# A change to a kernel

A Trainium2 kernel in Tile. Each change is traced through the code before it is run; then its result is given, and at the end why.

## The reference

~~~python
import jax, jax.numpy as jnp
from jax import lax
import numpy as np
D_MODEL = 1024
BATCH = 1
SEQ = 1024
DEPTH = 1
DEC_BATCH = 8
DEC_SEQ = 8
PAST_LEN = 8192
PAGE_SIZE = 128
N_META = 16
D_CONV = D_MODEL
D_POOL = D_MODEL
CONV_WIDTH = 31
POOL_WINDOWS = (2, 4, 8, 16)
N_POOL_GROUPS = len(POOL_WINDOWS)
POOL_GROUP = D_POOL // N_POOL_GROUPS
POOL_MAX = max(POOL_WINDOWS)
CONV_BUF = CONV_WIDTH - 1
POOL_BUF = POOL_MAX - 1
RMS_EPS = 1e-6
LN_EPS = 1e-5
SPLITS = (D_CONV, D_CONV, D_CONV, D_POOL, D_POOL, D_MODEL, D_MODEL)
D_IN = sum(SPLITS)
kernel_name = "gated_conformer_conv_multiscale_pool_decoder_step"
def rmsnorm(x, g):
    xf = x.astype(jnp.float32)
    y = xf * lax.rsqrt(jnp.mean(xf * xf, axis=-1, keepdims=True) + RMS_EPS)
    return (y * g.astype(jnp.float32)).astype(x.dtype)
def layernorm(x, g, b):
    xf = x.astype(jnp.float32)
    mu = jnp.mean(xf, axis=-1, keepdims=True)
    var = jnp.mean(jnp.square(xf - mu), axis=-1, keepdims=True)
    y = (xf - mu) * lax.rsqrt(var + LN_EPS)
    return (y * g.astype(jnp.float32) + b.astype(jnp.float32)).astype(x.dtype)
def causal_depthwise_conv(u, buf, w, b):
    ext = jnp.concatenate([buf.astype(u.dtype), u], axis=1)
    y = lax.conv_general_dilated(ext, w[:, None, :].astype(u.dtype), window_strides=(1,), padding='VALID',
                                 dimension_numbers=('NWC', 'WIO', 'NWC'), feature_group_count=u.shape[-1])
    return y + b.astype(u.dtype), ext[:, -CONV_BUF:]
def multiscale_pool(u, buf, start_pos):
    T = u.shape[1]
    ext = jnp.concatenate([buf.astype(u.dtype), u], axis=1)
    cs = jnp.cumsum(ext.astype(jnp.float32), axis=1)
    cs = jnp.pad(cs, ((0, 0), (1, 0), (0, 0)))
    hi = cs[:, POOL_BUF + 1:POOL_BUF + 1 + T]
    pos = start_pos + jnp.arange(T)
    outs = []
    for g, w in enumerate(POOL_WINDOWS):
        sl = slice(g * POOL_GROUP, (g + 1) * POOL_GROUP)
        lo = cs[:, POOL_BUF + 1 - w:POOL_BUF + 1 - w + T, sl]
        cnt = jnp.minimum(w, pos + 1).astype(jnp.float32)[None, :, None]
        outs.append((hi[..., sl] - lo) / cnt)
    mean = jnp.concatenate(outs, axis=-1)
    return (mean - u.astype(jnp.float32)).astype(u.dtype), ext[:, -POOL_BUF:]
def mixer_layer(x, buf_conv, buf_pool, start_pos, norm_g, w_in, conv_w, conv_b, ln_g, ln_b,
                w_conv_out, w_pool_mix, pool_scale, w_pool_out, w_out):
    h = rmsnorm(x, norm_g)
    z = jnp.einsum('btd,de->bte', h, w_in)
    idx = np.cumsum(SPLITS)[:-1].tolist()
    a_val, a_gate, a_silu, p_in, p_silu, g_a, g_b = jnp.split(z, idx, axis=-1)
    u = a_val * jax.nn.sigmoid(a_gate)
    c, new_conv = causal_depthwise_conv(u, buf_conv, conv_w, conv_b)
    c = jax.nn.silu(layernorm(c, ln_g, ln_b)) * jax.nn.silu(a_silu)
    br_a = jnp.einsum('btc,cd->btd', c, w_conv_out)
    pooled, new_pool = multiscale_pool(p_in, buf_pool, start_pos)
    B_, T_ = pooled.shape[:2]
    pg = pooled.reshape(B_, T_, N_POOL_GROUPS, POOL_GROUP)
    q = jnp.einsum('btgc,gce->btge', pg, w_pool_mix).reshape(B_, T_, D_POOL)
    q = q * pool_scale * jax.nn.silu(p_silu)
    br_b = jnp.einsum('btc,cd->btd', q, w_pool_out)
    merged = jax.nn.sigmoid(g_a) * br_a + jax.nn.sigmoid(g_b) * br_b
    return x + jnp.einsum('btd,de->bte', merged, w_out), new_conv, new_pool
def run_trunk(x, bufs_conv, bufs_pool, start_pos, norm_g, w_in, conv_w, conv_b, ln_g, ln_b,
              w_conv_out, w_pool_mix, pool_scale, w_pool_out, w_out, final_g):
    new_c, new_p = [], []
    for l in range(DEPTH):
        x, nc, npool = mixer_layer(x, bufs_conv[l], bufs_pool[l], start_pos, norm_g[l], w_in[l], conv_w[l],
                                   conv_b[l], ln_g[l], ln_b[l], w_conv_out[l], w_pool_mix[l], pool_scale[l],
                                   w_pool_out[l], w_out[l])
        new_c.append(nc)
        new_p.append(npool)
    return rmsnorm(x, final_g), jnp.stack(new_c), jnp.stack(new_p)
def setup_inputs(seed: int = 0) -> dict:
    key = jax.random.key(seed)
    ks = jax.random.split(key, 20)
    f32 = jnp.float32
    nrm = lambda k, s, sc: jax.random.normal(k, s, f32) * sc
    return {
        'x_prompt': nrm(ks[0], (BATCH, SEQ, D_MODEL), 1.0),
        'x_sample': nrm(ks[1], (DEC_BATCH, DEC_SEQ, D_MODEL), 1.0),
        'state_conv': nrm(ks[2], (DEPTH, DEC_BATCH, CONV_BUF, D_CONV), 0.5),
        'state_pool': nrm(ks[3], (DEPTH, DEC_BATCH, POOL_BUF, D_POOL), 1.0),
        'meta_tokens': nrm(ks[4], (N_META, D_MODEL), 1.0),
        'norm_g': 1.0 + nrm(ks[5], (DEPTH, D_MODEL), 0.1),
        'w_in': nrm(ks[6], (DEPTH, D_MODEL, D_IN), D_MODEL ** -0.5),
        'conv_w': nrm(ks[7], (DEPTH, CONV_WIDTH, D_CONV), CONV_WIDTH ** -0.5),
        'conv_b': nrm(ks[8], (DEPTH, D_CONV), 0.01),
        'ln_g': 1.0 + nrm(ks[9], (DEPTH, D_CONV), 0.1),
        'ln_b': nrm(ks[10], (DEPTH, D_CONV), 0.01),
        'w_conv_out': nrm(ks[11], (DEPTH, D_CONV, D_MODEL), D_CONV ** -0.5),
        'w_pool_mix': nrm(ks[12], (DEPTH, N_POOL_GROUPS, POOL_GROUP, POOL_GROUP), POOL_GROUP ** -0.5),
        'pool_scale': 1.0 + nrm(ks[13], (DEPTH, D_POOL), 0.1),
        'w_pool_out': nrm(ks[14], (DEPTH, D_POOL, D_MODEL), D_POOL ** -0.5),
        'w_out': nrm(ks[15], (DEPTH, D_MODEL, D_MODEL), D_MODEL ** -0.5),
        'final_g': 1.0 + nrm(ks[16], (D_MODEL,), 0.1),
    }
def reference(x_prompt, x_sample, state_conv, state_pool, meta_tokens, norm_g, w_in, conv_w, conv_b,
              ln_g, ln_b, w_conv_out, w_pool_mix, pool_scale, w_pool_out, w_out, final_g):
    B = x_prompt.shape[0]
    meta = jnp.broadcast_to(meta_tokens.astype(x_prompt.dtype)[None], (B, N_META, D_MODEL))
    xp = jnp.concatenate([meta, x_prompt], axis=1)
    zc = jnp.zeros((DEPTH, B, CONV_BUF, D_CONV), x_prompt.dtype)
    zp = jnp.zeros((DEPTH, B, POOL_BUF, D_POOL), x_prompt.dtype)
    yp, new_state_conv_prompt, new_state_pool_prompt = run_trunk(
        xp, zc, zp, 0, norm_g, w_in, conv_w, conv_b, ln_g, ln_b, w_conv_out, w_pool_mix,
        pool_scale, w_pool_out, w_out, final_g)
    y_prompt = yp[:, N_META:]
    y_sample, new_state_conv_sample, new_state_pool_sample = run_trunk(
        x_sample, state_conv, state_pool, PAST_LEN, norm_g, w_in, conv_w, conv_b, ln_g, ln_b,
        w_conv_out, w_pool_mix, pool_scale, w_pool_out, w_out, final_g)
    return (y_prompt, y_sample, new_state_conv_prompt, new_state_pool_prompt,
            new_state_conv_sample, new_state_pool_sample)
_drawn_inputs = setup_inputs
def setup_inputs(seed=0):
    import zlib
    import numpy as np
    out = dict(_drawn_inputs(seed))
    spreads = {}
    factors = {'conv_b': 8.0, 'ln_b': 30.904}
    for name, (base, spread) in spreads.items():
        noise = np.random.default_rng([zlib.crc32(name.encode()), seed]).standard_normal(out[name].shape)
        drawn = base * np.exp(spread * noise) if base else spread * noise
        out[name] = __import__('jax').numpy.asarray(drawn.astype(out[name].dtype))
    for name, factor in factors.items():
        out[name] = (out[name] * factor).astype(out[name].dtype)
    return out
~~~

## The kernel

This version passes the check below. Parts that the changes do not touch are left out, as marked.

~~~python
from collections import deque
from contextlib import ExitStack
import concourse.bass as bass
import concourse.tile as tile
from concourse import mybir
from concourse._compat import with_exitstack
F32 = mybir.dt.float32
F32R = mybir.dt.float32r
AF = mybir.ActivationFunctionType
ALU = mybir.AluOpType
AX = mybir.AxisListType
P = 128
D = 1024
NK = D // P
NQ = NK // 2
META = 16
SEQ = 1024
TP = META + SEQ
DB, DS = 8, 8
TS = DB * DS
TALL = TP + TS
N1 = TALL // 3
T2 = TALL - META
CW = 31
CB = CW - 1
PB = 15
HM, HP, HS = META // 2, SEQ // 2, TS // 2
HT = HM + HP + HS
H2 = HP + HS
UNITS1 = ((0, HT // 2), (HT // 2, HT))
UNITS2 = ((HM, HM + H2 // 2), (HM + H2 // 2, HT))
UNITS3 = ((0, H2 // 2), (H2 // 2, H2))
ES = CB + DS
PS = PB + DS
WINDOWS = (2, 4, 8, 16)
RMS_EPS = 1e-6
LN_EPS = 1e-5
NSLOT, NWS, NOP, NZ = 34, 10, 6, 11
WARM = 8
NX = 6
BLOCKS = "g0 v0 p6 p7 g1 v1"
ORDER = "g1 v1 g2 v2 g3 v3 q0 q1 q2 q3 b0 b1 b2 b3 a0 a1 a2 a3 s0 s1 s2 s3"
LEAD_LOAD, LEAD_SUM, LEAD_SPLIT = 8, 5, 4
T_PRODUCT = 3.0
ON_DVE = ("q4",)
def t_op(n):
    return 0.22 + n / 960
VG, GG, SG, PG, PSG, GAG, GBG = (8 * i for i in range(7))
OFF_NG, OFF_CB, OFF_LG, OFF_LB, OFF_PS, OFF_CW = 0, 8, 16, 24, 32, 40
NPAR = 40 + NK * CW
# ... lines 51 to 72 left out
):
    nc = tc.nc
    act, dve, pe, pool, sp = nc.scalar, nc.vector, nc.tensor, nc.gpsimd, nc.sync
    const = ctx.enter_context(tc.tile_pool(name="const", bufs=1))
    wp = ctx.enter_context(tc.tile_pool(name="wp", bufs=1))
    sl = ctx.enter_context(tc.tile_pool(name="sl", bufs=NSLOT))
    sm = ctx.enter_context(tc.tile_pool(name="sm", bufs=2))
    dram = ctx.enter_context(tc.tile_pool(name="dram", bufs=1, space=bass.MemoryType.DRAM))
    ps2 = ctx.enter_context(tc.tile_pool(name="ps2", bufs=4, space=bass.MemoryType.PSUM))
    def slot(name, shape=(T2,), dt=F32):
        return sl.tile([P, *shape], dt, tag="slot", name=name, bufs=NSLOT)
    def bank2(name):
        return ps2.tile([P, 2, 512], F32, tag="bank2", name=name, bufs=4)
    ctx.enter_context(tc.manual_schedule(engines={e.engine for e in (act, dve, pe, pool, sp)}))
    pv = const.tile([P, NPAR], F32, name="pv")
    ones32 = slot("ones32", (P,))
    ones = const.tile([P, P], F32R, name="ones")
    pool.memset(ones32, 1.0 / D)
    pool.tensor_copy(ones, ones32)
    def col(off, i):
        return pv[:, off + i : off + i + 1]
    def split(dst_h, dst_l, src):
        act.copy(dst_h, src)
        dve.tensor_tensor(dst_l, src, dst_h.bitcast(F32), ALU.subtract)
    def split_dma(dst_h, dst_l, src):
        act.copy(dst_h, src)
        act.mul(dst_l, dst_h.bitcast(F32), -1.0)
        pool.dma_start(out=dst_l, in_=src, accum_op=ALU.add)
    def half_raw(name):
        return wp.tile([P, NQ, P], F32, tag="ws", name=name, bufs=NWS)
    def op_tile(name, shape):
        return wp.tile([P, *shape], F32R, tag="wop", name=name, bufs=NOP)
    def half(name, n=HT, dt=F32):
        return wp.tile([P, n], dt, tag="z", name=name, bufs=NZ, padded_shape=[P, HT])
    def half2(name, n):
        return half(name, n).rearrange("p (a b) -> p a b", a=2)
    def v3(ap, n):
        return ap.rearrange("p (a b) -> p a b", b=n)
    def gemm(out, w, xs, units, ks, first, last):
        for k in ks:
            for i, (a, b) in enumerate(((0, 0), (0, 1), (1, 0))):
                for u, (lo, hi) in enumerate(units):
                    pe.matmul(
                        out[:, u, : hi - lo],
                        w(k, a),
                        xs(k, b)[:, lo:hi],
                        start=first and k == ks[0] and i == 0,
                        stop=last and k == ks[-1] and i == 2,
                        skip_group_check=True,
                    )
    due = []
    clock = {"pe": 0.0, "dve": 0.0, "step": 0}
    def defer(steps, run):
        due.append((clock["step"] + steps, run))
    def step(us):
        clock["step"] += 1
        clock["pe"] += us
        for x in [x for x in due if x[0] <= clock["step"]]:
            due.remove(x)
            x[1]()
    def refine(r, a, t):
        dve.tensor_tensor(t, r, r, ALU.mult)
        dve.scalar_tensor_tensor(t, t, -0.5, a, ALU.mult, ALU.mult)
        dve.scalar_tensor_tensor(r, t, 1.5, r, ALU.add, ALU.mult)
    def totals(s, n, name):
        return total_products(total_parts(s, n, name), n, name)
    def total_parts(s, n, name):
        hl = [slot(f"sum{x}_{name}", (2, n), F32R) for x in "hl"]
        split(hl[0], hl[1], s)
        return hl
# ... lines 143 to 156 left out
        act.activation(r, r, AF.Exp, scale=-0.5)
# ... lines 158 to 164 left out
    def scale_x(k, h, c):
        src = xs[k][:, h, c]
        hi, lo = xg[h][k][:, 0, c], xg[h][k][:, 1, c]
        act.mul(hi, src, col(OFF_NG, k))
        dve.scalar_tensor_tensor(lo, src, col(OFF_NG, k), hi.bitcast(F32), ALU.mult, ALU.subtract)
    warm = bank2("warm")
    for _ in range(WARM):
        pe.matmul(warm[:, 0, :P], ones32, ones32, start=True, stop=True)
    NF = 4
    d_raw = dram.tile([NK, P, 2, HT], F32, name="d_raw")
# ... lines 175 to 181 left out
    def raw_part(i, lo, hi):
        return w_raw[i][lo // NQ][:, lo % NQ : (hi - 1) % NQ + 1]
    def load_first(i, lo, hi):
        sp.dma_start(out=raw_part(i, lo, hi), in_=w_in[PG + i][:, lo:hi])
    def split_first(i, lo, hi):
        split(ws[i][0][:, lo:hi], ws[i][1][:, lo:hi], raw_part(i, lo, hi))
    def load_x(k, h, c):
        sp.dma_start(out=xs[k][:, h, c], in_=xT[k, :, h * HT + c.start : h * HT + c.stop])
# ... lines 190 to 204 left out
    def keep_raw(j, h, ps):
        z = half(f"rawp{j}{h}")
        act.copy(v3(z, HT // 2), ps[:, :, : HT // 2])
        act.dma_start(out=d_raw[j][:, h], in_=z)
    def plain(out, w, h, ks):
        gemm(
            out,
            lambda k, s: w[s][:, k],
            lambda k, s: xg[h][k][:, s],
            UNITS1,
            ks,
            ks[0] == 0,
            ks[-1] == NK - 1,
        )
# ... lines 219 to 237 left out
    def squares(ks):
        for k in ks:
            if k == 0:
                act.activation(xsum, xs[0], AF.Square)
            else:
                sq = slot(f"xsq{k}", (2, HT))
                act.activation(sq, xs[k], AF.Square)
                dve.tensor_tensor(xsum, xsum, sq, ALU.add)
# ... lines 246 to 249 left out
        ps = bank2(f"pp{i}0")
# ... lines 251 to 255 left out
    def plain1(i):
        outs[i] = bank2(f"pp{i}1")
        plain(outs[i], ws[i], 1, every)
    plain1(0)
# ... lines 260 to 262 left out
    hx = [[], []]
    def split_x(h, ks, how):
        for k in ks:
            t = slot(f"hx{h}{k}", (2, HT), F32R)
            how(t[:, 0], t[:, 1], xs[k][:, h])
            hx[h].append(t)
    def norm_x(ks):
        for k in ks:
            dve.scalar_tensor_tensor(xs[k], xs[k], col(OFF_NG, k), rms, ALU.mult, ALU.mult)
            split_x(0, (k,), split)
    plain1(1)
    keep_raw(1, 1, outs[1])
    plain1(2)
    norm_x((0,))
    keep_raw(2, 1, outs[2])
    norm_x((1, 2, 3))
    plain1(3)
    keep_raw(3, 1, outs[3])
# ... lines 281 to 283 left out
    norm_x((7,))
    split_x(1, (0, 1), split)
    plain1(5)
    keep_raw(5, 1, outs[5])
    split_x(1, (2, 3, 4, 5, 6, 7), split)
    todo = deque()
    def spend(n, count=1):
        clock["dve"] += count * t_op(n)
    def push(group, soon=False):
        todo.insert(1 if soon and todo else len(todo), deque(group))
    def fill(until=None):
        while todo and (until is None or clock["dve"] < until):
            if not todo[0]:
                todo.popleft()
                continue
            cost, run = todo[0].popleft()
            clock["dve"] += cost
            run()
    class Block:
        def __init__(self, src, name):
            self.name, self.src = name, src
        def load(self):
            self.raw = [half_raw(f"raw{b}_{self.name}") for b in range(2)]
            for b in range(2):
                sp.dma_start(out=self.raw[b], in_=self.src[:, b * NQ : (b + 1) * NQ])
        def split(self, how=split_dma):
            self.op = []
            for b in range(2):
                o = op_tile(f"w{b}_{self.name}", (2, NQ, P))
                how(o[:, 0], o[:, 1], self.raw[b])
                self.op.append(o)
        def __call__(self, k, s):
            return self.op[k // NQ][:, s, k % NQ]
    class Weights:
        def __init__(self, src, name):
            self.name = name
            a, b, c, d = (x[:, i * NQ : (i + 1) * NQ] for x in src for i in range(2))
            self.src = {"a": ("a", a), "q3": ("c", c), "q2": ("d", d), "b": ("b", b)}
            self.raw, self.op = {}, {}
        def load(self, what):
            if what in self.src:
                key, src = self.src[what]
                self.raw[key] = half_raw(f"{key}_{self.name}")
                sp.dma_start(out=self.raw[key], in_=src)
        def sum(self, what):
            sums = {"q3": (("q3", "a", "c"),), "q2": (("q1", "c", "d"), ("q2", "q1", "a")), "q4": (("q4", "q2", "b"),)}
            for key, x, y in sums.get(what, ()):
                self.raw[key] = half_raw(f"{key}_{self.name}")
                dve.tensor_tensor(self.raw[key], self.raw[x], self.raw[y], ALU.add)
                spend(512)
        def split(self, what):
            o = op_tile(f"wo{what}_{self.name}", (2, NQ, P))
            if what in ON_DVE:
                split(o[:, 0], o[:, 1], self.raw[what])
                spend(512)
            else:
                split_dma(o[:, 0], o[:, 1], self.raw[what])
            self.op[what] = o
    queue = []
    def prepare(t):
        for lead, f in (
            (LEAD_LOAD, Weights.load),
            (LEAD_SUM, Weights.sum),
            (LEAD_SPLIT, Weights.split),
        ):
            if 0 <= t + lead < len(queue):
                w, what = queue[t + lead]
                f(w, what)
    def product(out, w, t, units, first, last):
        prepare(clock["t"])
        gemm(out, lambda k, s: w[:, s, k], lambda k, s: t[k][:, s], units, tuple(range(NQ)), first, last)
        clock["t"] += 1
        step(T_PRODUCT)
    def seven(w, units, put):
        n = units[0][1] - units[0][0]
        name = w.name
        def product_of(out, what, t, first, last):
            product(out, w.op.pop(what), t_ops[t], units, first, last)
        def keep(what):
            z = half2(f"{what}_{name}", 2 * n)
            act.copy(z, x[:, :, :n])
            return z
        x = bank2(f"px_{name}")
        product_of(x, "a", "11", True, False)
        yield
        v = bank2(f"pv_{name}")
        product_of(v, "q3", "T3", True, False)
        yield
        y = bank2(f"py_{name}")
        act.copy(y[:, :, :n], x[:, :, :n])
        fill(clock["pe"])
        product_of(x, "q2", "T2", False, False)
        c2 = keep("c2")
        fill(clock["pe"])
        product_of(y, "b", "21", False, True)
        put(0, 0, y[:, :, :n])
        fill(clock["pe"])
        product_of(x, "q1", "T1", False, False)
        c4 = keep("c4")
        fill(clock["pe"])
        yield
        fill(clock["pe"] - t_op(2 * n))
        dve.scalar_tensor_tensor(c4, v[:, :, :n], -1.0, c4, ALU.mult, ALU.subtract)
        spend(2 * n)
        product_of(x, "q4", "22", False, True)
        put(0, 1, x[:, :, :n])
        yield
        fill(clock["pe"])
        product_of(v, "d", "T4", False, True)
        put(1, 1, c4)
        yield
        dve.scalar_tensor_tensor(c2, v[:, :, :n], -1.0, c2, ALU.mult, ALU.subtract)
        spend(2 * n)
        put(1, 0, c2)
        fill(clock["pe"])
    d_pool, d_q, d_sga, d_sgb, d_sa, d_c, d_tb = (
        dram.tile([NK, P, 2, H2], F32, name=f"d_{x}") for x in ("pool", "q", "sga", "sgb", "sa", "c", "tb")
    )
    st = ctx.enter_context(tc.tile_pool(name="st", bufs=2))
    def parts(z):
        return z[:, :HM], z[:, HM : HM + HP], z[:, HM + HP :]
    def parts4(z):
        return z[:, :HM], z[:, HM : HM + HP], v3(z[:, HM + HP :], DS)
    lraw = {}
    def pool_load(j):
        if j < NK:
            lraw[j] = [half(f"lraw{j}{h}") for h in range(2)]
            for h in range(2):
                sp.dma_start(out=lraw[j][h], in_=d_raw[j][:, h])
            lraw[j].append(st.tile([P, DB, PB], F32, tag="pst", name=f"pst{j}", bufs=3))
            sp.dma_start(out=lraw[j][2], in_=spool[j])
    def pool_work(j):
        w = WINDOWS[j // 2]
        cur = []
        def start():
            e = slot(f"pe{j}", (TP,))
            es = st.tile([P, DB, PS], F32, tag="pes", name=f"pes{j}", bufs=2)
            cur.extend((e, es, e, es))
            stage = lraw[j][2]
            for h in range(2):
                dst = (
                    e[:, h * HM : (h + 1) * HM],
                    e[:, META + h * HP : META + (h + 1) * HP],
                    es[:, h * DB // 2 : (h + 1) * DB // 2, PB:],
                )
                for o, r, f in zip(dst, parts4(lraw[j][h]), parts4(rms[:, h])):
                    if j < NX:
                        dve.tensor_tensor(o, r, f, ALU.mult)
                    else:
                        dve.tensor_copy(o, r)
            pool.tensor_copy(es[:, :, :PB], stage)
            pool.tensor_copy(stage, es[:, :, DS:])
            defer(2, lambda: sp.dma_start(out=o_pp[j], in_=e[:, TP - PB : TP]))
            defer(1, lambda: sp.dma_start(out=o_ps[j], in_=stage))
        def window(d):
            lo = 2 * d - 1
            s, ss = cur[2:]
            cur[2] = slot(f"pw{j}_{d}", (TP,))
            cur[3] = st.tile([P, DB, PS], F32, tag="pws", name=f"pws{j}_{d}")
            dve.tensor_tensor(cur[2][:, lo:], s[:, lo:], s[:, lo - d : TP - d], ALU.add)
            dve.tensor_tensor(cur[3][:, :, lo:], ss[:, :, lo:], ss[:, :, lo - d : PS - d], ALU.add)
        def last():
            e, es, s, ss = cur
            o = slot(f"pool{j}", (2, H2))
            dve.scalar_tensor_tensor(
                o[:, :, :HP], v3(s[:, META:], HP), 1.0 / w, v3(e[:, META:], HP), ALU.mult, ALU.subtract
            )
            for h in range(2):
                c = slice(h * DB // 2, (h + 1) * DB // 2)
                dve.scalar_tensor_tensor(
                    v3(o[:, h, HP:], DS), ss[:, c, PB:], 1.0 / w, es[:, c, PB:], ALU.mult, ALU.subtract
                )
            defer(1, lambda: sp.dma_start(out=d_pool[j], in_=o))
        work = [(0.0, lambda: pool_load(j + 1)), (2 * (t_op(HP) + 0.5), start)]
        d = 1
        while d < w:
            work.append((t_op(TP) + t_op(DB * PS), lambda d=d: window(d)))
            d *= 2
        work.append((t_op(SEQ) + t_op(TS), last))
        return work
    def flat(z):
        return z.rearrange("p a b -> p (a b)")
    def gate_pair(i, base, name, func, dst, keep=None, n=H2):
        def put(b, h, z):
            o = z
            if not b:
                o = half2(f"z{name}{i}{b}{h}", n)
            act.activation(o, z, func)
            if keep is None:
                act.dma_start(out=dst[2 * i + b][:, h], in_=flat(o))
            else:
                keep[2 * i + b, h] = flat(o)
        return [(w_in[base + 2 * i], w_in[base + 2 * i + 1], f"{name}{i}", UNITS2 if n == H2 else UNITS1, put)]
    glu_gate, pool_gate = {}, {}
    def value_pair(i):
        def put(b, h, z):
            glu(2 * i + b, h, glu_gate.pop((2 * i + b, h)), z)
            if (b, h) in ((0, 1), (1, 0)):
                Conv(2 * i + b)
        return [(w_in[VG + 2 * i], w_in[VG + 2 * i + 1], f"v{i}", UNITS1, put)]
    csum = []
    d_e = dram.tile([NK, P, CB + TP], F32, name="d_e")
    d_es = dram.tile([NK, P, DB, DS], F32, name="d_es")
    zeros = const.tile([P, CB], F32, name="zeros")
    pool.memset(zeros, 0.0)
    for i in range(NK):
        sp.dma_start(out=d_e[i][:, :CB], in_=zeros)
    class Conv:
        fetched, keep = [], False
        def __init__(self, i):
            self.i = i
            work = [(t_op(SEQ) if k else 0.75, lambda k=k: self.taps(k)) for k in range(CW)]
            work.insert(20, (0.0, self.join))
            work.insert(0, (0.0, self.sample_load))
            work += [(1.5, lambda b=b: self.sample(b)) for b in range(0, DB, 2)]
            push(work + [(0.0, self.store)])
            chunks.append(self)
            Conv.more()
        @staticmethod
        def more():
            for x in chunks:
                if len(Conv.fetched) < 2 and not hasattr(x, "e"):
                    Conv.fetched.append(x)
                    x.fetch()
        def fetch(self):
            i = self.i
            e = self.e = slot(f"ce{i}", (CB + TP,))
            sp.dma_start(out=e, in_=d_e[i])
            defer(3, lambda: sp.dma_start(out=o_cp[i], in_=e[:, TP : TP + CB]))
        def sample_load(self):
            i = self.i
            self.state = st.tile([P, DB, CB], F32, tag="cst", name=f"cst{i}", bufs=1)
            self.new = st.tile([P, DB, DS], F32, tag="csn", name=f"csn{i}", bufs=1)
            sp.dma_start(out=self.state, in_=sconv[i])
            sp.dma_start(out=self.new, in_=d_es[i])
        def join(self):
            i, state = self.i, self.state
            es = self.es = st.tile([P, DB, ES], F32, tag="ces", name=f"ces{i}", bufs=1)
            pool.tensor_copy(es[:, :, :CB], state)
            pool.tensor_copy(es[:, :, CB:], self.new)
            pool.tensor_copy(state, es[:, :, DS:])
            defer(1, lambda: sp.dma_start(out=o_cs[i], in_=state))
        def taps(self, k):
            i = self.i
            wk = col(OFF_CW, i * CW + k)
            s = v3(self.e[:, META + k : TP + k], HP)
            if k == 0:
                self.c = slot(f"c{i}", (2, H2))
            c = self.c[:, :, :HP]
            if k == 0:
                dve.tensor_scalar(c, s, wk, col(OFF_CB, i), ALU.mult, ALU.add)
            else:
                dve.scalar_tensor_tensor(c, s, wk, c, ALU.mult, ALU.add)
        def sample(self, b):
            i = self.i
            wk = pv[:, OFF_CW + i * CW : OFF_CW + (i + 1) * CW].unsqueeze(1).to_broadcast([P, DS, CW])
            tap = half(f"tap{i}{b}", 2 * DS * CW).rearrange("p (b t k) -> p b t k", b=2, t=DS)
            for b2 in range(2):
                src = self.es[:, b + b2, : DS + CW - 1]
                win = bass.AP(src.tensor, src.offset, [src.ap[0], [1, DS], [1, CW]])
                dve.tensor_tensor(tap[:, b2], win, wk, ALU.mult)
            cs = self.c[:, :, HP:]
            o = cs[:, b // 4, b % 4 * DS : (b % 4 + 2) * DS]
            dve.tensor_reduce(o, tap.rearrange("p b t k -> p (b t) k"), AX.X, ALU.add)
            if b == DB - 2:
                dve.tensor_scalar(cs, cs, col(OFF_CB, i), None, ALU.add)
        def store(self):
            Conv.fetched.remove(self)
            Conv.more()
            self.stored = not Conv.keep
            if self.stored:
                defer(2, self.put)
        def put(self):
            c = self.__dict__.pop("c")
            sp.dma_start(out=d_c[self.i], in_=c)
            if not csum:
                csum.append(dram.tile([P, 2, H2], F32, name="d_csum"))
                sp.dma_start(out=csum[0], in_=c)
            else:
                pool.dma_start(out=csum[0], in_=c, accum_op=ALU.add)
    chunks = []
    def glu(i, h, z, ps):
        dve.tensor_tensor(v3(z, HT // 2), ps, v3(z, HT // 2), ALU.mult)
        spend(HT)
        m, p, s = parts4(z)
        def out():
            lo = CB + META + h * HP
            sp.dma_start(out=d_e[i][:, lo : lo + HP], in_=p)
            sp.dma_start(out=d_e[i][:, CB + h * HM : CB + (h + 1) * HM], in_=m)
            sp.dma_start(out=d_es[i][:, h * DB // 2 : (h + 1) * DB // 2], in_=s)
        defer(1, out)
    sg = {}
    def put_block(kind, i, h, ps):
        if kind == "p":
            z = half(f"zp{i}{h}")
            act.copy(v3(z, HT // 2), ps)
            act.dma_start(out=d_raw[i][:, h], in_=z)
        elif kind == "g":
            sg[h] = half(f"zg{i}{h}")
            act.activation(v3(sg[h], HT // 2), ps, AF.Sigmoid)
        else:
            glu(i, h, sg.pop(h), ps)
    base = {"p": PG, "g": GG, "v": VG}
    blocks = [(b[0], int(b[1])) for b in BLOCKS.split()]
    ops = [Block(w_in[base[kind] + i], f"{kind}{i}") for kind, i in blocks]
    ops[0].load()
    ops[1].load()
    ops[0].split(split)
    t_ops = {"11": hx[0][:NQ], "21": hx[0][NQ:], "22": hx[1][NQ:]}
    def make_t(k, how):
        xa, xb = xs[k], xs[NQ + k]
        s3, s1, s2, s4 = (half(f"ts{i}{k}") for i in (3, 1, 2, 4))
        dve.tensor_tensor(s3, xb[:, 1], xa[:, 1], ALU.subtract)
        dve.tensor_tensor(s1, xa[:, 0], xa[:, 1], ALU.subtract)
        dve.scalar_tensor_tensor(s2, s1, -1.0, xb[:, 1], ALU.mult, ALU.subtract)
        dve.scalar_tensor_tensor(s4, s2, -1.0, xb[:, 0], ALU.mult, ALU.subtract)
        spend(HT, 4)
        for name, src in (("T3", s3), ("T2", s2), ("T1", s1), ("T4", s4)):
            t = slot(f"t{name}{k}", (2, HT), F32R)
            t_ops.setdefault(name, []).append(t)
            how(t[:, 0], t[:, 1], src)
    steps = {
        "g": lambda i: gate_pair(i, GG, "g", AF.Sigmoid, None, glu_gate, HT),
        "v": value_pair,
        "q": lambda i: gate_pair(i, PSG, "q", AF.Silu, None, pool_gate),
# ... lines 609 to 618 left out
    for n, (w, _) in enumerate(pairs):
# ... lines 620 to 622 left out
        queue += [(w, x) for x in ("q4", "d")]
    def of_half(t):
        return v3(t, H2 // 2)
    def fetch_half(src, h, name):
        t = half(f"{name}{h}", H2)
        sp.dma_start(out=t, in_=src[:, h])
        return t
    def gemm_half(name, w, xs, h, nk):
        ps = bank2(f"{name}{h}")
        gemm(ps, w, lambda k, s: xs[k][h][:, s], UNITS3, tuple(range(nk)), True, True)
        return ps[:, :, : H2 // 2]
    def operand(name, src, how):
        o = slot(name, (2, H2), F32R)
        how(o[:, 0], o[:, 1], src)
        return o
    class Mix:
        def __init__(self, g):
            self.g = g
            self.raw, self.x = {}, {}
        def load(self, h):
            for k in range(2):
                self.raw[k, h] = fetch_half(d_pool[2 * self.g + k], h, f"lp{2 * self.g + k}")
        def load_w(self):
            g = self.g
            self.wraw = half_raw(f"mraw{g}")
            sp.dma_start(out=self.wraw.rearrange("p k c -> p (k c)"), in_=w_mix[g].rearrange("p k c -> p (k c)"))
        def split_w(self):
            self.w = op_tile(f"m{self.g}", (2, 2, 2 * P))
            split(self.w[:, 0], self.w[:, 1], self.wraw.rearrange("p (k a) c -> p k (a c)", k=2))
            spend(512)
            del self.wraw
        def split(self, h):
            for k in range(2):
                self.x[k, h] = operand(f"px{2 * self.g + k}{h}", self.raw.pop((k, h)), split)
                spend(H2)
        def part(self, h, i):
            j = 2 * self.g + i
            ps = gemm_half(
                f"pmix{j}",
                lambda k, s: self.w[:, s, k, i * P : (i + 1) * P],
                [{h: self.x[k, h]} for k in range(2)],
                h,
                2,
            )
            step(1.5)
            return j, h, ps
        def gate(self, j, h, ps):
            z = pool_gate.pop((j, h))
            dve.scalar_tensor_tensor(of_half(z), ps, col(OFF_PS, j), of_half(z), ALU.mult, ALU.mult)
            spend(H2)
            defer(1, lambda: sp.dma_start(out=d_q[j][:, h], in_=z))
    po = [Block(w_po[d], f"po{d}") for d in range(NK)]
    co = [Block(w_co[d], f"co{d}") for d in range(NK)]
    pool_load(0)
    for j in range(NX):
        push(pool_work(j))
    for n, (kind, i) in enumerate(blocks):
        left = len(blocks) - n
        if n + 2 < len(blocks):
            ops[n + 2].load()
        if n + 1 < len(blocks):
            ops[n + 1].split(split)
            spend(512, 2)
        if left in (3, 2):
            make_t(3 - left, split_dma)
        if left == 1:
            for t in range(-LEAD_LOAD, -LEAD_SPLIT):
                prepare(t)
        for h in (0, 1) if left > 1 else (1, 0):
            ps = bank2(f"p{kind}{i}{h}")
            gemm(ps, ops[n], lambda k, s: hx[h][k][:, s], UNITS1, every, True, True)
            put_block(kind, i, h, ps[:, :, : HT // 2])
            step(2 * T_PRODUCT)
            if left == 1:
                for t in (-4, -3) if h else (-2, -1):
                    prepare(t)
                if h:
                    make_t(2, split)
                    make_t(3, split)
            if left > 1:
                fill(clock["pe"])
        if kind == "p":
            push(pool_work(i), soon=False)
        if kind == "v":
            Conv(i)
    clock["t"] = 0
    names = ORDER.split()
    first_q = names.index("q0")
    q, qraw = [], {}
    def load_q(j):
        qraw[j] = [fetch_half(d_q[j], h, f"lq{j}") for h in range(2)]
    def split_q(j):
        q.append([operand(f"q{j}{h}", z, split) for h, z in enumerate(qraw.pop(j))])
        spend(H2, 2)
    cur = pairs[0][1]
    next(cur), next(cur)
    after = iter(())
    mix = None
    for n in range(len(pairs)):
        nxt = pairs[n + 1][1] if n + 1 < len(pairs) else iter(())
        if mix:
            mix.split(0)
            mix.split_w()
            mix.load(1)
        if n + 1 == len(pairs):
            for j, t in enumerate((1, 1, 2, 2, 3, 4, 5, 5)):
                if j > 1:
                    defer(t - 2, lambda j=j: load_q(j)) if t > 2 else load_q(j)
                defer(t, lambda j=j: split_q(j))
            defer(1, po[0].load)
            defer(3, po[1].load)
            defer(5, lambda: po[0].split(split))
        next(after, None)
# ... lines 736 to 745 left out
        if 0 <= n - first_q < 4:
            coming = Mix(n - first_q)
            coming.load(0)
            coming.load_w()
        else:
            coming = None
        if n + 2 == len(pairs):
            load_q(0)
            load_q(1)
        next(cur)
        tail = mix.part(1, 1) if mix else None
        next(nxt, None)
        if tail:
            mix.gate(*tail)
        mix = coming
        after, cur = cur, nxt
    next(after, None)
    Conv.keep = True
    conv, cx, lsa, norm = {}, [], {}, {}
    def load_sa(i):
        if i < NK:
            lsa[i] = [fetch_half(d_sa[i], h, f"lsa{i}") for h in range(2)]
    def load_conv(lo, hi):
        for i in range(lo, hi):
            if getattr(chunks[i], "stored", False):
                conv[i] = slot(f"lc{i}", (2, H2))
                sp.dma_start(out=conv[i], in_=d_c[i])
    def load_sum():
        norm["sum"] = slot("lcsum", (2, H2))
        sp.dma_start(out=norm["sum"], in_=csum[0])
    def sum_rest(i):
        if not chunks[i].stored:
            conv[i] = chunks[i].c
            dve.tensor_tensor(norm["sum"], norm["sum"], conv[i], ALU.add)
    def begin_totals(key, name, work):
        parts_ = total_parts(norm[key], H2, name)
        def run():
            norm[name] = total_products(parts_, H2, name)
            push(work)
        defer(1, run)
    def centre(i):
        if i < NK:
            dve.tensor_tensor(conv[i], conv[i], norm["mean"], ALU.subtract)
            norm[i] = slot("vsum" if i == 0 else f"csq{i}", (2, H2))
            act.activation(norm[i], conv[i], AF.Square)
        if i > 1:
            dve.tensor_tensor(norm[0], norm[0], norm.pop(i - 1), ALU.add)
    def root():
        norm["rstd"] = inv_root(norm["var"], H2, LN_EPS, "c")
        load_sa(0)
        load_sa(1)
    def branch_a(i):
        load_sa(i + 2)
        cx.append([])
        dve.tensor_tensor(conv[i], conv[i], norm["rstd"], ALU.mult)
        act.activation(conv[i], conv[i], AF.Silu, bias=col(OFF_LB, i), scale=col(OFF_LG, i))
        for h in range(2):
            dve.tensor_tensor(conv[i][:, h], conv[i][:, h], lsa[i][h], ALU.mult)
            cx[i].append(operand(f"cx{i}{h}", conv[i][:, h], split))
    finish_a = [(5.0, root)] + [(5.2, lambda i=i: branch_a(i)) for i in range(NK)]
    squares_ = [(2.7, lambda i=i: centre(i)) for i in range(NK + 1)]
    squares_.append((1.3, lambda: begin_totals(0, "var", finish_a)))
    push([(1.3, lambda i=i: sum_rest(i)) for i in range(NK)] + [(1.3, lambda: begin_totals("sum", "mean", squares_))])
    for d in range(NK):
        (po + co)[d + 2].load()
        lb = [fetch_half(d_sgb[d], h, f"lb{d}") for h in range(2)]
        (po + co)[d + 1].split(split)
        spend(512, 2)
        for h in range(2):
            ps = gemm_half(f"ppo{d}", po[d], q, h, NK)
            dve.tensor_tensor(of_half(lb[h]), ps, of_half(lb[h]), ALU.mult)
            spend(H2)
            defer(1, lambda d=d, h=h, z=lb[h]: sp.dma_start(out=d_tb[d][:, h], in_=z))
            step(2 * T_PRODUCT)
            if d == 0:
                load_conv(h * 4, h * 4 + 4)
                if h:
                    load_sum()
            else:
                fill(clock["pe"])
    while todo or due:
        fill()
        step(0.0)
    mx = []
    wo = {}
    ltb, lga = {}, {}
    def load_merge(d):
        ltb[d] = [fetch_half(d_tb[d], h, f"ltb{d}") for h in range(2)]
        lga[d] = [fetch_half(d_sga[d], h, f"lga{d}") for h in range(2)]
    def load_wo(k, tiles):
        wo[k] = []
        for n in range(2):
            raw = half_raw(f"rawo{k}{n}").rearrange("p a b -> p (a b)")
            sp.dma_start(out=raw, in_=w_out[k][:, n * 512 : (n + 1) * 512])
            t = tiles(n)
            split(t[0], t[1], raw)
            wo[k].append(t)
    def wo_op(k):
        def tiles(n):
            o = op_tile(f"wo{k}{n}", (2, 512))
            return o[:, 0], o[:, 1]
        return tiles
    def wo_slot(k):
        def tiles(n):
            o = slot(f"wo{k}{n}", (2, 512), F32R)
            return o[:, 0], o[:, 1]
        return tiles
    def wo_ws(k):
        def tiles(n):
            return [
                wp.tile([P, 512], F32R, tag="ws", name=f"wo{k}{n}{s}", bufs=NWS) for s in "hl"
            ]
        return tiles
    load_merge(0)
    for d in range(NK):
        if d + 1 < NK:
            load_merge(d + 1)
        if d + 2 < NK:
            co[d + 2].load()
        if d + 1 < NK:
            co[d + 1].split(split)
        if d == 6:
            load_wo(0, wo_ws(0))
        if d == 7:
            load_wo(1, wo_op(1))
        mx.append([])
        for h in range(2):
            ps = gemm_half(f"pco{d}", co[d], cx, h, NK)
            ga = lga[d][h]
            dve.tensor_tensor(of_half(ga), ps, of_half(ga), ALU.mult)
            dve.tensor_tensor(ga, ga, ltb[d][h], ALU.add)
            mx[d].append(operand(f"mx{d}{h}", ga, split))
            step(6.0)
            if d == 7 and h == 0:
                for k in range(2, 6):
                    load_wo(k, wo_slot(k))
    for k in range(6, NK):
        load_wo(k, wo_slot(k))
    fgb = slot("fgb", (D,))
    sp.dma_start(out=fgb, in_=fg.to_broadcast([P, D]))
    def finish(xr, halves_, dst, name):
        s4 = sm.tile([P, 5], F32, tag="s4", name=f"s4_{name}")
# ... lines 888 to 890 left out
        for ns, add in halves_:
# ... lines 892 to 902 left out
        for ns, _ in halves_:
# ... lines 904 to 917 left out
    def prompt_tile(i, parts_):
        lo = i % 4 * P
        xr = slot(f"xr{i}", (D,))
        sp.dma_start(out=xr, in_=xres[i * P : i * P + P])
        h, l = (lambda k, s=s: mx[k][i // 4][:, s, lo : lo + P] for s in range(2))
        def part(ns):
            def add():
                ps = bank2(f"pwo{i}_{ns[0]}")
                project(ps, ((h, 0), (h, 1), (l, 0)), ns)
                c = slice(ns[0] * 512, ns[-1] * 512 + 512)
                dve.tensor_tensor(v3(xr[:, c], 512), ps[:, : len(ns)], v3(xr[:, c], 512), ALU.add)
            return ns, add
# ... lines 930 to 936 left out
    def sample_tile():
        xr = slot("xrs", (D,))
        sp.dma_start(out=xr[:TS], in_=xres[SEQ:])
        low = slot("low", (D,))
        hl = lambda k: both[:, k * P : (k + 1) * P]
        def add():
            ps = bank2("pwos")
            project(ps, ((hl, 0), (hl, 1)), range(2))
            act.copy(v3(low[:TS], 512), ps[TS:])
            dve.tensor_tensor(v3(xr[:TS], 512), ps[:TS], v3(xr[:TS], 512), ALU.add)
            dve.tensor_tensor(xr[:TS], xr[:TS], low[:TS], ALU.add)
# ... lines 948 to 952 left out
_INS = ["xT", "xres", "sconv", "spool", "par", "fg", "idn", "w_in", "w_co", "w_mix", "w_po", "w_out"]
_OUTS = [(SEQ, D), (TS, D), (NK, P, CB), (NK, P, PB), (NK, P, DB, CB), (NK, P, DB, PB)]
def kernel(**inputs):
# ... lines 956 to 958 left out
    g = {k: np.asarray(v) for k, v in inputs.items()}
    def blocks(w):
        return np.ascontiguousarray(w.reshape(NK, P, -1, P).transpose(2, 1, 0, 3))
    def cols(v):
        return v.reshape(NK, P).T
# ... lines 964 to 1001 left out
    for name in _INS:
        a = data[name]
        arrays[f"in_{name}"] = a
        args.append(nc.dram_tensor(f"in_{name}", a.shape, mybir.dt.from_np(a.dtype), kind="ExternalInput").ap())
    for i, shape in enumerate(_OUTS):
        args.append(nc.dram_tensor(f"out_{i}", shape, F32, kind="ExternalOutput").ap())
# ... lines 1008 to 1020 left out
~~~

## The check

Each version is built for the chip and then run in the instruction-level simulator with its race detector on. The run must end, and the outputs must be finite and agree with the reference within bounds. A version can fail by a data race, a semaphore race, a deadlock, NaN or inf, wrong values, a read of memory that it has not written, or a refusal by the build. The simulator fills memory that was never written with NaN and refuses most reads of bytes that still belong to an earlier tile. Tile gives a tile its slot at its first write; tiles of one tag take their slots in the order in which the code first writes them, while other ready work may be reordered; a deadlock over slots is found when the kernel is built.

## Change 1, to the kernel above

~~~diff
--- before.py
+++ after.py
@@ -41,7 +41,7 @@
 BLOCKS = "g0 v0 p6 p7 g1 v1"
 ORDER = "g1 v1 g2 v2 g3 v3 q0 q1 q2 q3 b0 b1 b2 b3 a0 a1 a2 a3 s0 s1 s2 s3"
 LEAD_LOAD, LEAD_SUM, LEAD_SPLIT = 8, 5, 4
-T_PRODUCT = 3.0
+T_PRODUCT, LAG = 3.0, 1.5
 ON_DVE = ("q4",)
 def t_op(n):
     return 0.22 + n / 960
@@ -266,11 +266,32 @@
             t = slot(f"hx{h}{k}", (2, HT), F32R)
             how(t[:, 0], t[:, 1], xs[k][:, h])
             hx[h].append(t)
+    class Block:
+        def __init__(self, src, name):
+            self.name, self.src = name, src
+        def load(self):
+            self.raw = [half_raw(f"raw{b}_{self.name}") for b in range(2)]
+            for b in range(2):
+                sp.dma_start(out=self.raw[b], in_=self.src[:, b * NQ : (b + 1) * NQ])
+        def split(self, how=split_dma):
+            self.op = []
+            for b in range(2):
+                o = op_tile(f"w{b}_{self.name}", (2, NQ, P))
+                how(o[:, 0], o[:, 1], self.raw[b])
+                self.op.append(o)
+        def __call__(self, k, s):
+            return self.op[k // NQ][:, s, k % NQ]
+    base = {"p": PG, "g": GG, "v": VG}
+    blocks = [(b[0], int(b[1])) for b in BLOCKS.split()]
+    ops = [Block(w_in[base[kind] + i], f"{kind}{i}") for kind, i in blocks]
     def norm_x(ks):
         for k in ks:
             dve.scalar_tensor_tensor(xs[k], xs[k], col(OFF_NG, k), rms, ALU.mult, ALU.mult)
             split_x(0, (k,), split)
     plain1(1)
+    ops[0].load()
+    ops[0].split(split)
+    ops[1].load()
     keep_raw(1, 1, outs[1])
     plain1(2)
     norm_x((0,))
@@ -292,28 +313,13 @@
     def push(group, soon=False):
         todo.insert(1 if soon and todo else len(todo), deque(group))
     def fill(until=None):
-        while todo and (until is None or clock["dve"] < until):
+        while todo and (until is None or clock["dve"] < until + LAG):
             if not todo[0]:
                 todo.popleft()
                 continue
             cost, run = todo[0].popleft()
             clock["dve"] += cost
             run()
-    class Block:
-        def __init__(self, src, name):
-            self.name, self.src = name, src
-        def load(self):
-            self.raw = [half_raw(f"raw{b}_{self.name}") for b in range(2)]
-            for b in range(2):
-                sp.dma_start(out=self.raw[b], in_=self.src[:, b * NQ : (b + 1) * NQ])
-        def split(self, how=split_dma):
-            self.op = []
-            for b in range(2):
-                o = op_tile(f"w{b}_{self.name}", (2, NQ, P))
-                how(o[:, 0], o[:, 1], self.raw[b])
-                self.op.append(o)
-        def __call__(self, k, s):
-            return self.op[k // NQ][:, s, k % NQ]
     class Weights:
         def __init__(self, src, name):
             self.name = name
@@ -371,13 +377,14 @@
         yield
         y = bank2(f"py_{name}")
         act.copy(y[:, :, :n], x[:, :, :n])
+        yield
         fill(clock["pe"])
         product_of(x, "q2", "T2", False, False)
         c2 = keep("c2")
         fill(clock["pe"])
         product_of(y, "b", "21", False, True)
+        fill(clock["pe"])
         put(0, 0, y[:, :, :n])
-        fill(clock["pe"])
         product_of(x, "q1", "T1", False, False)
         c4 = keep("c4")
         fill(clock["pe"])
@@ -386,12 +393,13 @@
         dve.scalar_tensor_tensor(c4, v[:, :, :n], -1.0, c4, ALU.mult, ALU.subtract)
         spend(2 * n)
         product_of(x, "q4", "22", False, True)
+        fill(clock["pe"])
         put(0, 1, x[:, :, :n])
         yield
-        fill(clock["pe"])
         product_of(v, "d", "T4", False, True)
         put(1, 1, c4)
         yield
+        fill(clock["pe"] - T_PRODUCT)
         dve.scalar_tensor_tensor(c2, v[:, :, :n], -1.0, c2, ALU.mult, ALU.subtract)
         spend(2 * n)
         put(1, 0, c2)
@@ -492,9 +500,9 @@
         fetched, keep = [], False
         def __init__(self, i):
             self.i = i
-            work = [(t_op(SEQ) if k else 0.75, lambda k=k: self.taps(k)) for k in range(CW)]
+            work = [(t_op(SEQ), lambda k=k: self.taps(k)) for k in range(1, CW)]
             work.insert(20, (0.0, self.join))
-            work.insert(0, (0.0, self.sample_load))
+            work.insert(0, (0.0, self.begin))
             work += [(1.5, lambda b=b: self.sample(b)) for b in range(0, DB, 2)]
             push(work + [(0.0, self.store)])
             chunks.append(self)
@@ -510,6 +518,13 @@
             e = self.e = slot(f"ce{i}", (CB + TP,))
             sp.dma_start(out=e, in_=d_e[i])
             defer(3, lambda: sp.dma_start(out=o_cp[i], in_=e[:, TP : TP + CB]))
+        def begin(self):
+            i = self.i
+            if hasattr(self, "c") or not hasattr(self, "e"):
+                return
+            self.c = slot(f"c{i}", (2, H2))
+            s = v3(self.e[:, META : TP], HP)
+            act.activation(self.c[:, :, :HP], s, AF.Identity, bias=col(OFF_CB, i), scale=col(OFF_CW, i * CW))
         def sample_load(self):
             i = self.i
             self.state = st.tile([P, DB, CB], F32, tag="cst", name=f"cst{i}", bufs=1)
@@ -527,15 +542,14 @@
             i = self.i
             wk = col(OFF_CW, i * CW + k)
             s = v3(self.e[:, META + k : TP + k], HP)
-            if k == 0:
-                self.c = slot(f"c{i}", (2, H2))
             c = self.c[:, :, :HP]
-            if k == 0:
-                dve.tensor_scalar(c, s, wk, col(OFF_CB, i), ALU.mult, ALU.add)
-            else:
-                dve.scalar_tensor_tensor(c, s, wk, c, ALU.mult, ALU.add)
+            dve.scalar_tensor_tensor(c, s, wk, c, ALU.mult, ALU.add)
+            if k == 1:
+                self.sample_load()
         def sample(self, b):
             i = self.i
+            if b == 0 and self is not chunks[-1]:
+                chunks[chunks.index(self) + 1].begin()
             wk = pv[:, OFF_CW + i * CW : OFF_CW + (i + 1) * CW].unsqueeze(1).to_broadcast([P, DS, CW])
             tap = half(f"tap{i}{b}", 2 * DS * CW).rearrange("p (b t k) -> p b t k", b=2, t=DS)
             for b2 in range(2):
@@ -583,12 +597,6 @@
             act.activation(v3(sg[h], HT // 2), ps, AF.Sigmoid)
         else:
             glu(i, h, sg.pop(h), ps)
-    base = {"p": PG, "g": GG, "v": VG}
-    blocks = [(b[0], int(b[1])) for b in BLOCKS.split()]
-    ops = [Block(w_in[base[kind] + i], f"{kind}{i}") for kind, i in blocks]
-    ops[0].load()
-    ops[1].load()
-    ops[0].split(split)
     t_ops = {"11": hx[0][:NQ], "21": hx[0][NQ:], "22": hx[1][NQ:]}
     def make_t(k, how):
         xa, xb = xs[k], xs[NQ + k]
@@ -668,6 +676,7 @@
             return j, h, ps
         def gate(self, j, h, ps):
             z = pool_gate.pop((j, h))
+            fill(clock["pe"])
             dve.scalar_tensor_tensor(of_half(z), ps, col(OFF_PS, j), of_half(z), ALU.mult, ALU.mult)
             spend(H2)
             defer(1, lambda: sp.dma_start(out=d_q[j][:, h], in_=z))
@@ -691,8 +700,10 @@
         for h in (0, 1) if left > 1 else (1, 0):
             ps = bank2(f"p{kind}{i}{h}")
             gemm(ps, ops[n], lambda k, s: hx[h][k][:, s], UNITS1, every, True, True)
+            step(2 * T_PRODUCT)
+            if kind == "v":
+                fill(clock["pe"])
             put_block(kind, i, h, ps[:, :, : HT // 2])
-            step(2 * T_PRODUCT)
             if left == 1:
                 for t in (-4, -3) if h else (-2, -1):
                     prepare(t)
@@ -715,7 +726,7 @@
         q.append([operand(f"q{j}{h}", z, split) for h, z in enumerate(qraw.pop(j))])
         spend(H2, 2)
     cur = pairs[0][1]
-    next(cur), next(cur)
+    next(cur), next(cur), next(cur)
     after = iter(())
     mix = None
     for n in range(len(pairs)):
@@ -757,6 +768,7 @@
         next(nxt, None)
         if tail:
             mix.gate(*tail)
+        next(nxt, None)
         mix = coming
         after, cur = cur, nxt
     next(after, None)
@@ -801,28 +813,35 @@
         act.activation(conv[i], conv[i], AF.Silu, bias=col(OFF_LB, i), scale=col(OFF_LG, i))
         for h in range(2):
             dve.tensor_tensor(conv[i][:, h], conv[i][:, h], lsa[i][h], ALU.mult)
-            cx[i].append(operand(f"cx{i}{h}", conv[i][:, h], split))
+            cx[i].append(operand(f"cx{i}{h}", conv[i][:, h], split_dma if i in (1, 3, 5) else split))
     finish_a = [(5.0, root)] + [(5.2, lambda i=i: branch_a(i)) for i in range(NK)]
     squares_ = [(2.7, lambda i=i: centre(i)) for i in range(NK + 1)]
     squares_.append((1.3, lambda: begin_totals(0, "var", finish_a)))
     push([(1.3, lambda i=i: sum_rest(i)) for i in range(NK)] + [(1.3, lambda: begin_totals("sum", "mean", squares_))])
+    lb = {}
+    def load_lb(d):
+        if d < NK:
+            lb[d] = [fetch_half(d_sgb[d], h, f"lb{d}") for h in range(2)]
+    load_lb(0)
     for d in range(NK):
         (po + co)[d + 2].load()
-        lb = [fetch_half(d_sgb[d], h, f"lb{d}") for h in range(2)]
-        (po + co)[d + 1].split(split)
-        spend(512, 2)
+        load_lb(d + 1)
+        (po + co)[d + 1].split(split_dma)
         for h in range(2):
             ps = gemm_half(f"ppo{d}", po[d], q, h, NK)
-            dve.tensor_tensor(of_half(lb[h]), ps, of_half(lb[h]), ALU.mult)
+            step(2 * T_PRODUCT)
+            if d < 2:
+                load_conv(d * 4 + h * 2, d * 4 + h * 2 + 2)
+            if d == 2 and h == 0:
+                load_sum()
+            if d == 7 and h == 0:
+                co[1].split(split_dma)
+            if d > 0:
+                fill(clock["pe"])
+            z = lb[d][h]
+            dve.tensor_tensor(of_half(z), ps, of_half(z), ALU.mult)
             spend(H2)
-            defer(1, lambda d=d, h=h, z=lb[h]: sp.dma_start(out=d_tb[d][:, h], in_=z))
-            step(2 * T_PRODUCT)
-            if d == 0:
-                load_conv(h * 4, h * 4 + 4)
-                if h:
-                    load_sum()
-            else:
-                fill(clock["pe"])
+            defer(1, lambda d=d, h=h, z=z: sp.dma_start(out=d_tb[d][:, h], in_=z))
     while todo or due:
         fill()
         step(0.0)
@@ -862,15 +881,23 @@
             load_merge(d + 1)
         if d + 2 < NK:
             co[d + 2].load()
-        if d + 1 < NK:
+        if 0 < d < NK - 1:
             co[d + 1].split(split)
         if d == 6:
             load_wo(0, wo_ws(0))
         if d == 7:
             load_wo(1, wo_op(1))
         mx.append([])
+        if d == 0:
+            early = {(d, h): bank2(f"pco{d}{h}") for d in range(2) for h in range(2)}
+            for k in range(NK):
+                for (d_, h), ps in early.items():
+                    gemm(ps, co[d_], lambda k, s: cx[k][h][:, s], UNITS3, (k,), k == 0, k == NK - 1)
         for h in range(2):
-            ps = gemm_half(f"pco{d}", co[d], cx, h, NK)
+            if d < 2:
+                ps = early[d, h][:, :, : H2 // 2]
+            else:
+                ps = gemm_half(f"pco{d}", co[d], cx, h, NK)
             ga = lga[d][h]
             dve.tensor_tensor(of_half(ga), ps, of_half(ga), ALU.mult)
             dve.tensor_tensor(ga, ga, ltb[d][h], ALU.add)
~~~

### Trace

1. Hunks in order.
 - `LAG = 1.5` is added; `fill` compares against `until + LAG`.
 - `Block`, `base`, `blocks` and `ops` move up; block 0 is loaded and split, and block 1 loaded, right after `plain1(1)` (tags `ws`, `wop`).
 - `seven`: a new `yield` after the `y` copy, and fills moved (PSUM tag `bank2`).
 - `Conv`: tap 0 becomes ScalarE `begin`, `sample_load` moves into tap 1, and `sample(0)` begins the next chunk (tags `slot`, `cst`, `csn`).
 - `gate` gets a fill.
 - Block loop: `step(2 * T_PRODUCT)` moves before `put_block`, and a fill is added for kind `v`.
 - Pair loop: one more `next`.
 - Tail: `split_dma` for cx 1, 3 and 5; `lb` prefetched (tag `z`); step moved ahead of the multiply; `load_conv`/`load_sum` spread over d 0..2; `co[1]` split early; four `pco` accumulators interleaved over k.

2. `fill(None)`: does `until + LAG` add to None? `until is None or ...` short-circuits, so the final `fill()` is legal.

3. `Block` names: `half_raw`, `op_tile`, `split_dma`, `split`, `w_in` and `sp` all stand above the new place. `ops[0].split` reads `self.raw`, set by the `load` one line before. `ops[1]` is split in trip n=0, after its load. The `ws` and `wop` occupancy by the first blocks lies partly in left-out lines, so no slot total is formed here.

4. `begin`: ScalarE computes `Identity(scale*in + bias)` with two [P,1] columns of `pv`, SBUF to SBUF; both pointer operands are legal by the Trainium skill's ScalarE page. The formula w0*x + b equals the old `tensor_scalar`. The source `e[:, META : TP]` has 1024 columns, viewed as (2, 512), which matches `c[:, :, :HP]`. `begin` returns when `e` is missing; would taps then lack `c`? A group runs in FIFO order, and `store` removes its chunk and calls `Conv.more()` before the next group starts. The next chunk therefore has `e` when its own `begin` entry runs.

5. Work list of a chunk: 30 taps for k=1..30, `join` at index 20, then `begin` at index 0. Tap 1 calls `sample_load`, which sets `state` and `new`; `join` follows tap 20 and reads them. Those names exist in time.

6. Who writes `d_e` before `fetch` reads it? Writers are the zeros for columns 0..29 and `glu`'s `out`, which writes `d_e[i][:, lo : lo + HP]` with `lo = CB + META + h * HP`, plus the meta part. `out` is not issued at once: `defer(1, out)`. `defer` stores `clock["step"] + 1`, and only `step` runs due entries. The reader is `sp.dma_start(out=e, in_=d_e[i])` in `fetch`, issued directly.

7. The block loop by hand, old order, n=1 (`v0`), starting at step S. h=0: `put_block` defers to S+1, `step` reaches S+1 and issues out(0). h=1: `put_block` defers to S+2, `step` reaches S+2 and issues out(1). Then `Conv(0)` fetches. Both halves were written.

8. New order, same block. h=0: `step` reaches S+1, then `put_block` defers out(0) to S+2. h=1: `step` reaches S+2 and issues out(0), then `put_block` defers out(1) to S+3. What remains before `if kind == "v": Conv(i)` is `if left > 1: fill(clock["pe"])`. Does that fill step? `fill` pops work and adds to `clock["dve"]`; pool work only defers more. No `step` is called, so out(1) stays in `due`.

9. `Conv(0)` is built: `chunks.append(self)`, then `Conv.more()`. `Conv.fetched` is empty, so its length 0 is below 2 and `x.fetch()` runs immediately. The load covers all CB+TP = 1070 columns. Written by then: 0..29, meta 30..37 and prompt 46..557. Not yet written: meta 38..45 and prompt 558..1069. Those writes are traced only at the next block's first `step`. Tile's dependencies follow the traced order, so it makes the later write wait on this read and not the reverse. `d_e` is a fresh DRAM tile with no other writer, so those bytes were never written.

10. Could `d_es` escape? `sample_load` runs at tap 1. `pool_work` groups 0..5 were pushed earlier, and those not yet run lie ahead of it in `todo`, so it may come late enough. That does not help `e`, whose only load is in `fetch`.

11. Block n=5 (`v1`, left 1) runs h=1 then h=0. Its h=0 `out` is likewise pending when `Conv(1)` is built. If fewer than two chunks are fetched, which holds with only chunk 0 in the list, it reads d_e[1] short of the h=0 part: prompt columns 46..557 and meta 30..37. The same fault occurs a second time.

12. Consumers: `begin` for chunk 0 reads e columns 16..1039, including 38..45 and 558 up, and each later tap reads columns from 558 up too. `o_cp` stores `e[:, TP:]`, columns 1040..1069, all unwritten. The fault is not hidden by later work.

13. Tail places. `co[1].split_dma` at d=7, h=0: `co[1].load` was made at d=7 through `(po + co)[9]`, so its raw exists. The operands of po[7], co[0] and co[1] make 6 `wop` slots of 6. In the next loop `0 < d < NK - 1` splits co[2] to co[7], so none is missed. `load_lb(d+1)` is bounded by `d < NK`. Live `z` tiles are at most 4 of `lb` and 6 of `lsa` during a fill, 10 of 11.

14. `load_sum` at d=2, h=0 comes before that trip's fill, but fills start with d=1. `sum_rest(i)` acts on `norm["sum"]` only when a chunk is unstored. It is not settled here whether earlier groups keep `todo` busy through d=1. This would be a Python-level failure at most, and it rests on clock values not formed here.

15. `early`: four `bank2` tiles are the four PSUM slots. Each has its own start at k=0 and its own banks, so no start flag clears another's written bits. The lambda is used at once, so its late binding of `h` is harmless. `split_dma` for cx writes `dst_l` by a GpSimd accumulate DMA, which may cast and accumulate as the Trainium skill's DMA page allows; Tile orders it after `act.mul`.

16. The extra `yield` in `seven` is matched by three `next` calls at the start and one more per pair, except where lines 736 to 745 are left out. No verdict rests on that.

17. Weighing: steps 8 and 9 are certain on every schedule, because the order is fixed by the traced program. The first meeting is chunk 0's fetch DMA, which reads half of `d_e[0]` before anything has written it. A NaN report would be of the same fault. The forecast is a failure as a read of never-written memory, with a NaN report as the nearest alternative.

Verdict before the run: it reads memory that it has not written, or goes out of bounds (chance of passing: 3 in 100).

### Result

The version produced NaN or inf.

~~~text
NonfiniteError: d_e_990 has 66560 nan elements, 48.598130841121495%
~~~

## Trying a fix

Steps 8 and 9 found this. `d_e_990` holds 128 x 1070 values; the 66560 NaN are 128 x 520, the missing 8 meta and 512 prompt columns, or 48.6%. `Conv` must be built after the deferred writes, in `value_pair` too, so that `store` cannot fetch it early either.

~~~diff
--- before.py
+++ after.py
@@ -488,5 +488,5 @@
             glu(2 * i + b, h, glu_gate.pop((2 * i + b, h)), z)
             if (b, h) in ((0, 1), (1, 0)):
-                Conv(2 * i + b)
+                defer(1, lambda: Conv(2 * i + b))
         return [(w_in[VG + 2 * i], w_in[VG + 2 * i + 1], f"v{i}", UNITS1, put)]
     csum = []
@@ -716,5 +716,5 @@
             push(pool_work(i), soon=False)
         if kind == "v":
-            Conv(i)
+            defer(1, lambda i=i: Conv(i))
     clock["t"] = 0
     names = ORDER.split()
~~~

Entries due at one step run in the order in which they were deferred, so `out` is traced before its chunk exists and can be fetched. `Conv(0)` is still pushed before `pool_work(6)`, and `Conv(1)` comes at the first product. The risks are `slot` pressure, since `begin` now holds the next chunk's `c` early beside two `ce` tiles and the pool tiles, and a hidden fault around `load_sum` or the left-out pair lines. A pass is more likely than not. Chance of passing: 77 in 100.

The patched version passed the check.

The pass confirms that deferring `Conv` cures the fault in the simulator; the patched version was not run on a chip. The block-loop line alone covers the chunk of step 9. The `value_pair` line was not tested alone, so its need is unproven. The whole `d_e` tile holds eight chunks; the 128 x 1070 values counted above are the one slice `d_e[i]` that the load reads. Given up is a little lead: a chunk's work and its load are traced only at the next `step`. In the block loop no `fill` stands between the old place of `Conv(i)` and that `step`; in `value_pair` the `fill` right after `put(1, 0, c2)` can no longer reach the work of the chunk deferred there. The rest of the change stays.

## Why change 1 failed

The rule comes from the code and the check: a `due` entry runs only inside `step`, dependencies follow the traced order, and the simulator fills memory that was never written with NaN. Before the change, the `step` after `put_block` flushed `out` ahead of `Conv(i)`. In `value_pair` the protection was likely that `Conv.fetched` already held two chunks.

A chip would be harmed too (not run): about half of chunk 0's convolution input would be whatever DRAM held.

The trace in hindsight. Step 17's ranking was not right: it forecast "a read of never-written memory, with a NaN report as the nearest alternative", and the check reported NaN. Steps 8 and 9 decided the case.

Step 11's second fault, chunk 1 missing its h=0 part, is real by the code but shown by no run. The patched version removes it with the same deferral. The trace did not examine `value_pair`, where `Conv` also directly follows `glu`.

The pass settles step 14's doubt about `load_sum` for this build, and step 16's count of `next` calls, which rested on left-out lines.

To carry over. When a change moves the call that flushes deferred stores, list every reader traced after the new position and check that the stores it needs have been issued by then, because dependencies follow the traced order.
